# A change to a kernel

A Trainium2 kernel in Tile. Each change is traced through the code before it is run; then its result is given, and at the end why.

## The inputs

From the reference program:

~~~python
D_MODEL = 1024
BATCH = 1
SEQ = 512
DEPTH = 2
N_MIXERS = 2
EXPAND = 2
D_INNER = EXPAND * D_MODEL
CONV_WIDTH = 31
CONV_IN_PROJ = 3 * D_INNER
RET_HEADS = 4
RET_QK_DIM = D_MODEL // RET_HEADS
RET_V_DIM = D_INNER // RET_HEADS
RET_IN_PROJ = 2 * RET_HEADS * RET_QK_DIM + 2 * D_INNER
CHUNK = 128
ROPE_BASE = 10000.0
EPS = 1e-6
N_CONV_LAYERS = (DEPTH + 1) // 2
N_RET_LAYERS = DEPTH // 2
_first_inputs = first_inputs
_narrow_inputs = first_inputs
CTX_LEN = 256
GRID_W = 64
HEAD_DIM = 64
N_HEADS = 8
N_KV_HEADS = 2
GQA = N_HEADS // N_KV_HEADS
ATTN_WIDTH = N_HEADS * HEAD_DIM
KV_WIDTH = N_KV_HEADS * HEAD_DIM
WINDOW = 128
ATTN_BLOCK = 128
ATTN_SCALE = HEAD_DIM ** -0.5
CONV_WIDTH_2 = D_MODEL // 4
GM_WIDTH = D_MODEL // 4
GM_GROUPS = 4
GM_HEAD = GM_WIDTH // GM_GROUPS
MIX_WIDTH = ATTN_WIDTH + CONV_WIDTH_2 + GM_WIDTH
IN_WIDTH = ATTN_WIDTH + 2 * KV_WIDTH + 3 * CONV_WIDTH_2 + 2 * GM_WIDTH
N_GROUPS = 4
EXP_PER_GROUP = 8
TOP_K = 2
D_EXPERT = D_MODEL // 2
def setup_inputs(seed=0):
    out = dict(first_inputs(seed))
    for name, value in second_inputs(seed + 1).items():
        if name != "x":
            out[name + "_2"] = value
    return out
def setup_inputs(seed=0):
    import zlib
    import numpy as np
    out = dict(_drawn_inputs(seed))
    spreads = {}
    factors = {'attn_sink_2': 8.0, 'gm_bs_2': 8.0, 'b_rg_2': 5.139, 'b_re_2': 5.978}
    for name, (base, spread) in spreads.items():
        noise = np.random.default_rng([zlib.crc32(name.encode()), seed]).standard_normal(out[name].shape)
        drawn = base * np.exp(spread * noise) if base else spread * noise
        out[name] = __import__('jax').numpy.asarray(drawn.astype(out[name].dtype))
    for name, factor in factors.items():
        out[name] = (out[name] * factor).astype(out[name].dtype)
    return out
~~~

## The kernel

This version passes the check below. Parts that the changes do not touch are left out, as marked.

~~~python
import math
from collections import deque
from contextlib import ExitStack, contextmanager
import numpy as np
import concourse.bass as bass
import concourse.tile as tile
from concourse import mybir
from concourse._compat import with_exitstack
F32 = mybir.dt.float32
F32R = mybir.dt.float32r
BF16 = mybir.dt.bfloat16
I32 = mybir.dt.int32
# ... lines 13 to 17 left out
P = 128
D = 1024
S = 512
NT = S // P
KD = D // P
DI = 2048
KI = DI // P
TAPS = 31
RH = 4
EPS = 1e-6
HD = 64
NG, EPG = 4, 8
NE = NG * EPG
DEPTH = 3
# ... lines 32 to 38 stand in the diff
def const_arrays():
    c = {}
    c["ident"] = np.eye(P, dtype=np.float32)
    f = np.float32(10000.0) ** (-np.arange(P, dtype=np.float32) / np.float32(P))
    c["invf"] = f.astype(np.float32)[:, None]
    sel = np.zeros((P, 1), np.float32)
    sel[::32] = 1.0 / DI
    c["selmean"] = sel
    sel = np.zeros((P, 32), np.float32)
# ... lines 48 to 50 left out
    p = np.arange(P, dtype=np.float64)[:, None]
    n = np.arange(S, dtype=np.float64)[None, :]
    dec = []
    for h in range(RH):
        g = 1.0 - 2.0 ** (-5.0 - h)
        dec.append(np.where(n >= p, g ** np.maximum(n - p, 0.0), 0.0) / 16.0)
    c["dec"] = np.concatenate(dec, 1).astype(np.float32)
    dd = np.arange(P) % HD
    fr = (np.float32(10000.0) ** (-np.arange(16, dtype=np.float32) / np.float32(16))).astype(np.float32)
    t = np.arange(S)
    pos = np.where((dd < 32)[:, None], (t // 64)[None, :], (t % 64)[None, :]).astype(np.float32)
    ang = (pos * fr[dd % 16][:, None]).astype(np.float32).astype(np.float64)
    c["rcos"] = np.cos(ang).astype(np.float32)
    c["rsin"] = np.sin(ang).astype(np.float32)
    rot = np.zeros((P, P), np.float32)
# ... lines 66 to 71 left out
    i = np.arange(P)
    c["maskl"] = np.where(i[None, :] >= i[:, None], 0.0, -1e30).astype(np.float32)
    c["maskr"] = np.where(i[None, :] <= i[:, None], 0.0, -1e30).astype(np.float32)
    c["tri"] = (i[:, None] < i[None, :]).astype(np.float32)
    c["slot"] = np.tile((i % BS).astype(np.float32), (P, 1))
    c["slots"] = np.tile(i.astype(np.float32), (P, 1))
    e = np.arange(NE)[:, None]
    c["tab"] = np.tile((16 * e + np.arange(2)).reshape(-1).astype(np.float32), (P, 1))
# ... lines 80 to 86 stand in the diff
def const_layout():
    off, lay = 0, {}
    for k, a in const_arrays().items():
        lay[k] = (off, a.shape[1])
        off += a.shape[1]
    return lay, off
def const_pack():
    return np.ascontiguousarray(np.concatenate(list(const_arrays().values()), 1))
# ... lines 95 to 101 left out
class Net:
    GAIN, NP = 0.7, 13
    def __init__(self, ctx, tc, aps):
# ... lines 105 to 107 left out
        self.cp = ctx.enter_context(tc.tile_pool(name="cp", bufs=1))
        self.ps = ctx.enter_context(tc.tile_pool(name="ps", bufs=8, space=PSUM))
        self.dp = ctx.enter_context(tc.tile_pool(name="dp", bufs=1, space=DRAM))
        self.ring = ctx.enter_context(tc.tile_pool(name="ring", bufs=4))
        lay, w = const_layout()
        self.clay = lay
        self.small = ctx.enter_context(tc.tile_pool(name="small", bufs=1))
        self.x = self.cp.tile([P, NT, D], F32, name="x")
        for t in range(NT):
            nc.sync.dma_start(self.x[:, t], aps["x"][0, t * P:(t + 1) * P])
        self.ident = self.const("ident", self.cp)
# ... lines 119 to 126 stand in the diff
        self.pre = {}
    def nm(self, s):
        self.n += 1
        return f"{s}_{self.n}"
    def const(self, key, pool, queue=None):
        o, w = self.clay[key]
        t = pool.tile([P, w], F32, name=f"c_{key}")
        (queue or self.nc.scalar).dma_start(t, self.a["consts"][:, o:o + w])
        return t
    def bank(self):
        return self.ps.tile([P, 512], F32, tag="ps", name=self.nm("ps"))
    def wslot(self, pool=None, dt=F32):
        return (pool or self.ring).tile([P, 8, 512], dt, tag="w", name=self.nm("w"))
# ... lines 140 to 149 left out
    def rsqrt(self, v, n, eng=None):
        nc = self.nc
        eng = eng or nc.vector
        i = self.tmp.tile([P, n], I32, tag=f"rsi{n}", name=self.nm("rs"))
        h = self.tmp.tile([P, n], F32, tag=f"rsh{n}", name=self.nm("rs"))
        a = self.tmp.tile([P, n], F32, tag=f"rsa{n}", name=self.nm("rs"))
        nc.vector.tensor_scalar(i, v.bitcast(I32), 1, None, op0=ALU.logical_shift_right)
        nc.vector.tensor_scalar(i, i, -1.0, float(0x5F3759DF), op0=ALU.mult, op1=ALU.add)
# ... lines 158 to 168 left out
    def columns(self, vecs, pool, name):
# ... lines 170 to 178 left out
        nc.tensor.transpose(ps[:, :rows], r[:rows], self.ident[:rows, :rows])
# ... lines 180 to 182 left out
    def phase(self, name, pages):
# ... lines 184 to 187 left out
        st.callback(lambda old: self.__dict__.update(old), {k: self.__dict__.get(k) for k in ("tmp", "bc")})
        self.tmp = ent(self.tc.tile_pool(name="tmp_" + name, bufs=2))
        self.bc = ent(self.tc.tile_pool(name="bc_" + name, bufs=1))
# ... lines 191 to 193 left out
    def pieces(self, pool=None, first=None):
        left = [first] if first is not None else []
        def get(*shape):
# ... lines 197 to 201 left out
            return t.rearrange(f"p ({' '.join(names)}) -> p {' '.join(names)}", **dict(zip(names, shape)))
        return get
    def split(self, raw, dst=None):
        h, l = dst or (self.page("wh", F32R), self.page("wl", F32R))
        self.nc.scalar.copy(h, raw)
        self.nc.vector.tensor_tensor(l, raw, h.bitcast(F32), op=ALU.subtract)
        return h, l
    def rms_start(self, pool=None, slot=None):
        self.xn, self.xslot = {}, slot
# ... lines 211 to 215 left out
    def rms_T(self, gcol):
# ... lines 217 to 219 left out
        nc.vector.tensor_scalar(v, v, 1.0 / D, EPS, op0=ALU.mult, op1=ALU.add)
# ... lines 221 to 225 left out
        def make(k):
            ps = self.bank()
            c = (k % 4) * P
            for t in range(NT):
                nc.tensor.transpose(ps[:, t * P:(t + 1) * P], xn[t, k // 4][:, c:c + P], self.ident)
            h, l = self.page("hT", F32R), self.page("hT", F32R)
            nc.scalar.activation(h, ps, AF.Copy, scale=gcol[:, k:k + 1])
            nc.vector.scalar_tensor_tensor(l, ps, gcol[:, k:k + 1], h.bitcast(F32), op0=ALU.mult, op1=ALU.subtract)
            return h, l
        return Made(make)
    def mm3(self, out, sh, sl, mh, ml, first, last):
        mm = self.nc.tensor.matmul
        mm(out, lhsT=sh, rhs=mh, start=first, stop=False)
        mm(out, lhsT=sh, rhs=ml, start=False, stop=False)
        mm(out, lhsT=sl, rhs=mh, start=False, stop=last)
    def split_cols(self, w, k, js):
        nc, n = self.nc, len(js) * P
        raw = w[:, k].rearrange("p (q c) -> p q c", c=P)[:, js[0]:js[-1] + 1:js[1] - js[0]]
        if n <= 256:
            pg = self.page("w2", F32R)
# ... lines 246 to 250 left out
        nc.vector.tensor_tensor(view(l), raw, view(h).bitcast(F32), op=ALU.subtract)
# ... lines 252 to 257 left out
    def proj_cols(self, w, hT, done, groups=((0, 1), (2, 3)), then=None):
        cost = 0.06 + 0.54 * len(groups[0]) / 4
        for i, js in enumerate(groups):
            banks = [self.bank() for _ in js]
            for k in range(KD):
                hi, lo = hT(k)
                wh, wl = self.cols_parts(w, k, js)
                self.pre.pop((id(w), js, k))
                for n, b in enumerate(banks):
                    c = slice(n * P, (n + 1) * P)
                    self.mm3(b, wh[:, c], wl[:, c], hi, lo, k == 0, k == KD - 1)
# ... lines 269 to 274 left out
            for j, b in zip(js, banks):
                done(j, b)
    def proj_rows(self, parts, hT, banks, nk=KD, then=None):
        for k in range(nk):
            wh, wl = parts(k)
            hi, lo = hT(k)
            for t, b in enumerate(banks):
                s = slice(t * P, (t + 1) * P)
# ... lines 283 to 289 left out
    def load_w(self, src, pool=None):
        w = self.wslot(pool)
        self.nc.sync.dma_start(w, src.rearrange("(k p) f -> p k f", p=P))
        return w
    def out_proj(self, w, yT, after, between, late):
        nc = self.nc
        def parts(half):
            ws = [self.load_w(w[r * D:(r + 1) * D, half * 512:(half + 1) * 512]) for r in range(2)]
            def raw(k):
                if (half, k) == (1, 6):
# ... lines 300 to 305 left out
        for half in range(2):
            banks = [self.bank() for _ in range(NT)]
            self.proj_rows(pt[half], yT, banks, KI, None if half else pt[1])
            for t in range(NT):
                xs = self.x[:, t, half * 512:(half + 1) * 512]
                nc.vector.tensor_tensor(xs, xs, banks[t], op=ALU.add)
                after(t, half)
    def conv(self):
        nc, a = self.nc, self.a
        bc = self.bc
# ... lines 316 to 318 left out
        cols = self.columns([a["conv_norm"][0], a["conv_dw_b"][0], a["conv_ln_g"][0], a["conv_ln_b"][0],
                             a["ret_norm"][0]], self.cp, "cols")
# ... lines 321 to 326 left out
        dwT = bc.tile([P, KI, TAPS], F32, name="dwT")
        for q, dw in enumerate(dws):
            ps = self.bank()
            for i in range(4):
                nc.tensor.transpose(ps[:, i * 32:i * 32 + TAPS], dw[:TAPS, i * P:(i + 1) * P],
                                    self.ident[:TAPS, :TAPS])
            nc.vector.tensor_copy(dwT[:, q * 4:q * 4 + 4],
                                  ps[:, :128].rearrange("p (m k) -> p m k", k=32)[:, :, :TAPS])
        ones32 = bc.tile([P, 32], F32, name="ones32")
        nc.vector.memset(ones32, 1.0)
        selmean = self.const("selmean", bc, nc.gpsimd)
# ... lines 338 to 341 left out
        def statistics():
            for b, i in zip(sums, range(2)):
                for m, *r in squares:
                    g = m % 4
                    nc.tensor.matmul(b[32 * g:32 * g + 32], lhsT=ones32, rhs=r[i], start=m < 4, stop=m >= KI - 4,
                                     skip_group_check=True, tile_position=(0, 32 * g))
            squares.clear()
        def dwconv(m, u):
# ... lines 350 to 364 left out
            def last():
                c, sq = cs[m], self.page("sq")
# ... lines 367 to 373 left out
            aside = [(0.0, (lambda t=t: side(t))) for t in range(npool)]
# ... lines 375 to 396 left out
        def chunk(j):
# ... lines 398 to 400 left out
            for q, o in enumerate((1, 0)):
                src = w_in[:, o * DI + j * 256:o * DI + (j + 1) * 256]
# ... lines 403 to 424 left out
        part = [self.page("part") for _ in range(2)]
# ... lines 426 to 439 left out
        for q, src in enumerate((r, st[:, 0])):
# ... lines 441 to 509 left out
    def retention(self, cos, sin):
# ... lines 511 to 580 left out
                ss = self.tmp.tile([P, 1], F32, tag="vs", name=self.nm("vs"), bufs=4)
# ... lines 582 to 590 left out
        def finish(h, yT, then):
            for n in range(2):
                banks = [self.bank() for _ in range(NT)]
                self.proj_rows(wo(h)[n], yT, banks, 4, then if n else wo(h)[1])
                for t in range(NT):
                    xs = self.x[:, t, n * 512:(n + 1) * 512]
# ... lines 597 to 666 left out
    def scale_rows(self):
        g, b = self.vec(self.a["ln2_g_2"][0], self.spare[:2]), self.vec(self.a["ln2_b_2"][0], self.spare[2:])
        for h in range(2):
            for v in (g[h], b[h]):
                self.nc.gpsimd.tensor_scalar(v, v, ALPHA, None, op0=ALU.mult)
            for t in range(NT):
                xs = self.x[:, t, h * 512:(h + 1) * 512]
                self.nc.gpsimd.tensor_tensor(xs, xs, g[h], op=ALU.mult)
                self.nc.gpsimd.tensor_tensor(xs, xs, b[h], op=ALU.add)
    def vec(self, src, dst=None, queue=None):
# ... lines 677 to 707 left out
        self.ring2 = self.ctx.enter_context(self.tc.tile_pool(name="ring2", bufs=4))
# ... lines 709 to 736 left out
    def ada_load(self, n):
        for _ in range(min(n, len(self.ada_todo))):
            l, c = self.ada_todo.popleft()
            if c % 4 == 0:
# ... lines 741 to 743 left out
                src = self.a["b_ada_2"][l, c * 512:(c + 4) * 512].rearrange("(g f) -> g f", g=4)
# ... lines 745 to 752 left out
    def ada_chunk(self, l, c, w):
        nc, a = self.nc, self.a
        b = self.bank()
        for i in range(2):
            for g in range(4):
                k = 2 * g + i
                nc.tensor.matmul(b[32 * g:32 * g + 32], lhsT=self.cact[:, k], rhs=w[:, k], start=i == 0, stop=i == 1,
                                 skip_group_check=True, tile_position=(0, 32 * g))
        part = self.page("ada") if self.ada_slot is None else self.ada_slot[:, c % 4]
        nc.scalar.copy(part, b)
        self.ada_parts.append(part)
        if len(self.ada_parts) == 4:
# ... lines 765 to 768 left out
            for g in range(4):
                nc.tensor.matmul(b[32 * g:32 * g + 32], lhsT=self.selmod, rhs=self.ada_parts[g], start=True, stop=True,
                                 skip_group_check=True, tile_position=(0, 32 * g))
# ... lines 772 to 775 left out
    def bcast(self, src, pool=None, name="bcast", add=None):
# ... lines 777 to 801 left out
    def attn_consts(self, l):
        nc, bc, ld = self.nc, self.bc, self.ald
# ... lines 804 to 856 left out
    def attention(self, l, rows):
# ... lines 858 to 861 left out
        mm = nc.tensor.matmul
        lo64, hi64 = slice(0, HD), slice(HD, P)
        half = (lo64, hi64)
        nt = NT if last else NT + NC_
# ... lines 866 to 925 left out
        def gm_mix():
            for tp in range(nt // 2):
                b = self.bank()
                gv, gu = (d[tp].rearrange("p (t g d) -> p g t d", t=2, g=4) for d in (gvp, gup))
                bv = b.rearrange("p (g t d) -> p g t d", g=4, t=2)
# ... lines 931 to 1019 left out
        def values(src, n, dst):
# ... lines 1021 to 1023 left out
            for t in range(n // P):
                nc.tensor.transpose(b[:, t * P:(t + 1) * P], vT[:, t * P:(t + 1) * P], self.ident)
# ... lines 1026 to 1058 left out
        def cdone2(j, b):
            if j < 2:
                nc.scalar.copy(cc["c"][:, j * 256:(j + 1) * 256], b)
            else:
                c = slice((j - 2) * 256, (j - 1) * 256)
# ... lines 1064 to 1068 left out
        turned = []
        def done0(r, b):
            turned.append((r, rope(b)))
            if r % 2:
# ... lines 1073 to 1075 left out
                while turned:
                    r, t = turned.pop(0)
# ... lines 1078 to 1084 left out
        if not last:
            for n in range(NC_):
                units += [(qc, n, 0, 0, mixc, rp) for rp in range(2)]
            for rp in range(2):
                for i, m in enumerate(halves(L[:, 5 + rp])):
# ... lines 1090 to 1095 left out
        def scores(u, i):
            qs, n, lo, hi, _, rp = units[u]
            d, r, nl = st[u], 2 * rp + i, (hi - lo) * P
            tok = slice(n * P, (n + 1) * P)
            mx = small("mx", 2, 2)
            bl = {}
            for g in range(2 if nl else 0):
                b = bl[g] = self.bank()
                ks = slice(lo * P, hi * P)
                mm(b[:, :nl], lhsT=qs[r][g][:, tok], rhs=kk[g][:, ks], start=True, stop=False)
                marks = ([(0, "maskl")] if lo < n else []) + ([(nl - P, "maskr")] if hi > n + 1 else [])
                mm(b[:, :nl], lhsT=qs[r][g][:, tok], rhs=kl[g][:, ks], start=False, stop=not marks)
                for j, (o, m) in enumerate(marks):
                    mm(b[:, o:o + P], lhsT=self.identb, rhs=self.mask[m], start=False, stop=j == len(marks) - 1)
            b = self.bank()
            for g in range(2):
                c = slice(g * 256, (g + 1) * 256)
                mm(b[:, c], lhsT=qs[r][g][:, tok], rhs=kkc[g], start=True, stop=False)
                mm(b[:, c], lhsT=qs[r][g][:, tok], rhs=klc[g], start=False, stop=True)
# ... lines 1115 to 1120 left out
            def exponentials():
                pc = d["pc"][i] = pg("pc")
                for g in range(2):
                    bias = d["nm"][:, i, g:g + 1]
                    c = slice(g * 256, (g + 1) * 256)
# ... lines 1126 to 1140 left out
        def turn(u, j):
            d, nb = st[u], units[u][3] - units[u][2]
            b, t = self.bank(), pg("pT")
            for g in range(2):
                for i in range(2):
                    src = d["pl"][i, g][:, j * P:(j + 1) * P] if j < nb else \
                        d["pc"][i][:, g * 256 + (j - nb) * P:g * 256 + (j - nb + 1) * P]
                    nc.tensor.transpose(b[:, (2 * g + i) * P:(2 * g + i + 1) * P], src, self.ident)
            nc.vector.tensor_copy(t, b)
            return t
        def apply(u, j, t):
# ... lines 1152 to 1155 left out
            for g in range(2):
                vs = v[:, (lo + j) * P + g * HD:(lo + j) * P + (g + 1) * HD] if j < nb else \
                    vc[:, (j - nb) * P + g * HD:(j - nb) * P + (g + 1) * HD]
                mm(d["ob"][half[g], :256], lhsT=vs, rhs=t[:, g * 256:(g + 1) * 256], start=j == 0,
                   stop=j == nb + NC_ - 1, skip_group_check=True, tile_position=(0, g * HD))
        def finish(u):
            _, n, _, _, out, rp = units[u]
            d = st.pop(u)
            for i in range(2):
                c = slice(256 + i * P, 256 + (i + 1) * P)
                for g in range(2):
                    mm(d["ob"][half[g], c], lhsT=d["rs"][:, 2 * g + i:2 * g + i + 1].to_broadcast([P, HD]), rhs=self.ident, start=True, stop=True,
                       skip_group_check=True, tile_position=(0, g * HD))
# ... lines 1169 to 1182 left out
        for u in range(len(units)):
            nk = units[u][3] - units[u][2] + NC_
            more = u + 1 < len(units)
# ... lines 1186 to 1188 left out
            for j in range(nk):
                if j == o and more:
                    start(u + 1)
                    first = scores(u + 1, 0)
                ts.append(turn(u, j))
                if j == o + 1 and more:
                    first()
                    second = scores(u + 1, 1)
                if j == min(3, nk - 1) and more:
                    second()
                if j and more:
                    apply(u, j - 1, ts[j - 1])
            if not more:
                next(out)
            for j in range(nk - 1 if more else 0, nk):
                apply(u, j, ts[j])
            finish(u)
            if last:
# ... lines 1207 to 1210 left out
                if u >= 2:
                    next(vectors, None)
# ... lines 1213 to 1215 left out
            else:
# ... lines 1217 to 1220 left out
                next(vectors, None)
# ... lines 1222 to 1224 left out
            if u == len(units) - 2:
                deque(vectors)
                out = self.mix_out(l, mix, mixc)
                next(out)
        deque(out)
    def mod_vec(self, l, q, i):
        return self.mod[l][q, i * D:(i + 1) * D]
    def vectors(self, l):
        nc, a, bc = self.nc, self.a, self.bc
        qs = range(1 if l else 2)
        n = NG + NE
        self.ab = V = self.wslot(self.ring2)
        lg, lb = (self.vec(a[k][l], self.spare[2 * i:2 * i + 2], nc.gpsimd) for i, k in enumerate(("ln1_g_2", "ln1_b_2")))
# ... lines 1238 to 1251 left out
        for i, v in enumerate((a["ln1_g_2"][l], a["ln1_b_2"][l])):
            nc.gpsimd.dma_start(r[8 * i:8 * i + 8, :P], v.rearrange("(k p) -> k p", p=P))
        for q in qs:
            nc.gpsimd.dma_start(r[16 + 16 * q:32 + 16 * q, :P], self.mod[l][q, 3 * D:5 * D].rearrange("(k p) -> k p", p=P))
        weights = lambda: self.page("wr")[:, :8 * n].rearrange("p (k n) -> p k n", n=n)
        wr, (bias, tri) = weights(), (lambda t: (t[:, :n], t[:, n:n + P]))(self.page("rb"))
        nc.gpsimd.dma_start(wr[:, :, 0:NG], a["w_rg_2"][l].rearrange("(k p) f -> p k f", p=P))
        nc.gpsimd.dma_start(wr[:, :, NG:], a["w_re_2"][l].rearrange("(k p) f -> p k f", p=P))
# ... lines 1260 to 1266 stand in the diff
        o = self.clay["tri"][0]
        nc.gpsimd.dma_start(tri, a["consts"][:, o:o + P])
        yield
        m = 16 + 16 * len(qs)
        b = self.bank()
        nc.tensor.transpose(b[:, :m], r[:m, :P], self.ident[:m, :m])
        nc.vector.tensor_copy(c[:, :m], b[:, :m])
        self.wq, self.cr = [], bc.tile([P, len(qs), n], F32, name="cr")
        cb = self.bank()
        for q in qs:
# ... lines 1277 to 1281 left out
            for k in range(KD):
                nc.tensor.matmul(cb[:, q * n:(q + 1) * n], lhsT=sh[:, k:k + 1].to_broadcast([P, P]), rhs=wr[:, k],
                                 start=k == 0, stop=k == KD - 1)
# ... lines 1285 to 1294 left out
    def load_out(self, l, half, pool):
        c = slice(half * 512, (half + 1) * 512)
# ... lines 1297 to 1307 left out
    def norm_add(self, t, h, b, gain, tail):
        nc = self.nc
        o, xs = self.page("o"), self.rows(t)[:, h * 512:(h + 1) * 512]
        nc.vector.tensor_tensor(o, b, gain, op=ALU.mult)
        (nc.vector if tail else nc.gpsimd).tensor_tensor(xs, xs, o, op=ALU.add)
        nc.vector.bn_stats(self.nst[:, t, h], xs)
    def norm_apply(self, ts, tail=False, eng=None):
# ... lines 1315 to 1317 left out
        s = slice(ts[0], ts[-1] + 1)
# ... lines 1319 to 1325 left out
        for i, t in enumerate(ts):
            for h in range(2):
                xs = self.rows(t)[:, h * 512:(h + 1) * 512]
                if tail and h:
                    nc.vector.tensor_scalar(xs, xs, r[:, i:i + 1], nm[:, i:i + 1], op0=ALU.mult, op1=ALU.add)
                else:
                    nc.scalar.activation(xs, xs, AF.Identity, scale=r[:, i:i + 1], bias=nm[:, i:i + 1])
    def mix_out(self, l, mix, mixc):
        nc = self.nc
        last = l == 1
        nt = NT if last else NT + NC_
        groups = [(0, 1), (2, 3)] if last else [(4, 5), (0, 1), (2, 3)]
        self.wq_start(l)
        self.hxd = self.dp.tile([nt * P * 2, 512], F32, name=f"hxd{l}")
        hv = self.hxd.rearrange("(t p h) f -> t h p f", p=P, h=2)
        n = NG + NE
        PH, PL = (self.wslot(dt=F32R) for _ in range(2))
        def part(k):
            x = self.split(mix.pop(k), (PH[:, k], PL[:, k]))
            if last:
                return (x,)
            cp = self.page("cp", F32R)
            return x, self.split(mixc.pop(k), (cp[:, :256], cp[:, 256:]))
        parts = Made(part)
# ... lines 1350 to 1355 left out
        def product(ts, banks, w, ks):
            for k in ks:
                wh, wl = w(k)
                for t, b in zip(ts, banks):
                    h, lo = parts(k)[t // NT]
                    s = slice(t % NT * P, (t % NT + 1) * P)
                    self.mm3(b, h[:, s], lo[:, s], wh, wl, k == order[0], k == order[-1])
        def add(ts, banks, half, tail):
            for t, b in zip(ts, banks):
                self.norm_add(t, half, b, self.g1[t // NT][half], tail)
        def expert_rows(ts):
            for t in ts:
                for h in range(2):
                    A, B = self.ab[:, 4 * (t // NT) + h], self.ab[:, 4 * (t // NT) + 2 + h]
                    g, xs = self.page("h2"), self.rows(t)[:, h * 512:(h + 1) * 512]
                    nc.vector.tensor_tensor(g, xs, A, op=ALU.mult)
                    nc.gpsimd.tensor_tensor(g, g, B, op=ALU.add)
                    nc.sync.dma_start(hv[t, h], g)
        def router(ts):
            for t in ts:
                for h in range(2):
                    b, x = self.bank(), self.page("xT")
                    for k in range(4):
                        nc.tensor.transpose(b[:, k * P:(k + 1) * P],
                                            self.rows(t)[:, (4 * h + k) * P:(4 * h + k + 1) * P], self.ident)
# ... lines 1381 to 1385 left out
        ts = [t for g in groups for t in g]
# ... lines 1387 to 1397 left out
        for i, ts in enumerate(groups):
# ... lines 1399 to 1414 left out
    def expert_tile(self):
# ... lines 1416 to 1420 left out
        if m < 2:
            src = a[("w1_2", "w3_2")[m]][l, e].rearrange("(k p) f -> p k f", p=P)
            dst, k = w, 4
        else:
            src = a["w2_2"][l, e].rearrange("(k p) f -> p k f", p=P)
            dst, k = w.rearrange("p (k n) f -> p k (n f)", n=2), 2
        for i in range(2):
            s = slice(i * k, (i + 1) * k)
            ld = self.nc.sync.dma_start(dst[:, s], src[:, s])
            self.loads.append(ld.ins)
            if len(self.loads) > DEPTH:
                dep = mybir.DependencyInfo(mybir.DependencyClass.Sync, mybir.DependencyReason.DATA)
                self.tc.add_manual_dep(ld.ins, self.loads[-DEPTH-1].name, dep, reason="queue depth")
        self.wt[e, m] = w
    def wq_start(self, l):
        self.wq_ = deque((l, e, m) for e in ORDER for m in range(3))
        self.wn, self.wt, self.loads = 0, {}, []
    def moe(self, l):
        nt = NT if l else NT + NC_
        tok = nt * P
        self.yd = self.dp.tile([tok * 4, 512], F32, name=f"yd{l}")
        with self.phase(f"ex{l}", 0):
            self.experts(l, nt)
    def route(self, l, nt):
        nc, bc = self.nc, self.bc
        tok, n = nt * P, NG + NE
        gate, rev = self.gate, self.rc["rev"]
        small = self.pieces()
        tl = lambda k, *sh: small(*sh)
        bro = lambda v, *sh: v.to_broadcast([P, *sh])
        tt, ts = nc.vector.tensor_tensor, nc.vector.tensor_scalar
        lg = tl("lg", nt, n)
        b = self.logits[:, :nt * n].rearrange("p (t n) -> p t n", n=n)
        for q in range(1 if l else 2):
            t = slice(0, NT) if q == 0 else slice(NT, nt)
            tt(lg[:, t], b[:, t], bro(self.cr[:, q:q + 1], lg[:, t].shape[1], n), op=ALU.add)
        g, e = lg[:, :, 0:NG], lg[:, :, NG:].rearrange("p t (g i) -> p t g i", g=NG)
        def first_max(v, n, k):
            m, o, w = tl(k + "m", nt), tl(k + "o", nt, n), tl(k + "w", nt)
            nc.vector.tensor_reduce(m, v, axis=AX.X, op=ALU.max)
            tt(o, v, bro(m[:, :, None], nt, n), op=ALU.is_equal)
            tt(o, o, bro(rev[:, None, :n], nt, n), op=ALU.mult)
            nc.vector.tensor_reduce(w, o, axis=AX.X, op=ALU.max)
            tt(o, o, bro(w[:, :, None], nt, n), op=ALU.is_equal)
            return m, o
        gm, og = first_max(g, NG, "g")
        pick, es = tl("pick", nt, NG, EPG), tl("es", nt, EPG)
        tt(pick, e, bro(og[:, :, :, None], nt, NG, EPG), op=ALU.mult)
# ... lines 1469 to 1472 left out
        oh = tl("oh", 2, nt, NE)
        for k, o in enumerate((o1, o2)):
            tt(oh[:, k].rearrange("p t (g i) -> p t g i", g=NG), bro(og[:, :, :, None], nt, NG, EPG),
               bro(o[:, :, None, :], nt, NG, EPG), op=ALU.mult)
        sb = self.pgp.tile([P, 1024], BF16, tag="pg", name=self.nm("sb"))[:, :(nt + 1) * NE]
        sb = sb.rearrange("p (t e) -> p t e", e=NE)
        nc.vector.memset(sb[:, nt], 0.0)
        tt(sb[:, :nt], oh[:, 0], oh[:, 1], op=ALU.add)
        b = self.bank()[:, :(nt + 1) * NE].rearrange("p (t e) -> p t e", e=NE)
        nc.tensor.matmul(b, lhsT=self.trib, rhs=sb, start=True, stop=False)
        for u in range(nt):
            nc.tensor.matmul(b[:, u + 1:], lhsT=self.oneb, rhs=sb[:, u:u + 1].to_broadcast([P, nt - u, NE]), start=False,
                             stop=u == nt - 1)
        rank = tl("rank", nt, NE)
        tt(rank, b[:, :nt], bro(self.rc["ecol"][:, None, :], nt, NE), op=ALU.add)
        nc.vector.tensor_copy(self.cnt, b[:, nt])
        place = self.place[:, :2 * nt]
        for k in range(2):
            tt(oh[:, k], oh[:, k], rank, op=ALU.mult)
# ... lines 1492 to 1511 stand in the diff
        tt(ge, g, bro(gm[:, :, None], nt, NG), op=ALU.subtract)
        tt(m2, m2, m1, op=ALU.subtract)
        nc.scalar.activation(ge, ge, AF.Exp)
        nc.scalar.activation(m2, m2, AF.Exp)
        nc.vector.tensor_reduce(gs, ge, axis=AX.X, op=ALU.add)
        ts(m1, m2, 1.0, None, op0=ALU.add)
        tt(m1, m1, gs, op=ALU.mult)
        nc.vector.reciprocal(gate[:, :nt, 0], m1)
        tt(gate[:, :nt, 1], gate[:, :nt, 0], m2, op=ALU.mult)
    def split_place(self, n, size):
        nc = self.nc
        place = self.place[:, :n]
        col, low = (self.tmp.tile([P, n], F32, tag=k, name=self.nm(k), bufs=1) for k in ("scol", "slow"))
        magic = 12582912.0
        ts = nc.vector.tensor_scalar
        ts(col, place, 1.0 / size, -0.5 * (size - 1) / size, op0=ALU.mult, op1=ALU.add)
        ts(col, col, magic, magic, op0=ALU.add, op1=ALU.subtract)
        nc.vector.scalar_tensor_tensor(low, col, -float(size), place, op0=ALU.mult, op1=ALU.add)
        return col, low
    def slot_lists(self, nt):
        nc = self.nc
        fp = mybir.dt.float16
        n, w = 2 * nt, 2 * NE
        slots, tab, val = self.rc["slot"], self.rc["tab"], self.big["val"][:, :n]
        col, low = self.split_place(n, BS)
        b = self.bank()[:, :w]
        sa, va = (self.pgp.tile([P, 1024], fp, tag="pg", name=self.nm("sva"))[:, :n * m].rearrange(
            "p (i s) -> p i s", i=n) for m in (BS, w))
        bro = lambda v, m: v[:, :, None].to_broadcast([P, n, m])
        tt = nc.vector.tensor_tensor
        tt(sa, slots[:, None, :BS].to_broadcast([P, n, BS]), bro(low, BS), op=ALU.is_equal)
        tt(va, tab[:, None].to_broadcast([P, n, w]), bro(col, w), op=ALU.is_equal)
        tt(va, va, bro(val, w), op=ALU.mult)
        for i in range(n):
            for q in range(P // BS):
                nc.tensor.matmul(b[q * BS:(q + 1) * BS], lhsT=sa[:, i], rhs=va[:, i], start=i == 0, stop=i == n - 1,
                                 skip_group_check=True, tile_position=(0, q * BS))
        return b
    def experts(self, l, nt):
        nc, tc, bc = self.nc, self.tc, self.bc
# ... lines 1552 to 1562 stand in the diff
        def lists():
            n, w, fp = 2 * nt, NE * nt, mybir.dt.float16
            ts = nc.vector.tensor_scalar
            col, low = self.split_place(n, P)
            v = self.bank()[:, :w]
            for i in range(n):
                sa = tmp.tile([P, P], fp, tag="sa", name=self.nm("sa"))
                va = tmp.tile([P, w], fp, tag="va", name=self.nm("va"))
                ts(sa, slots, low[:, i:i + 1], val[:, i:i + 1], op0=ALU.is_equal, op1=ALU.mult)
                ts(va.rearrange("p (e i) -> p e i", e=NE), tabs, col[:, i:i + 1], None, op0=ALU.is_equal)
                yield
                mm(v, lhsT=sa, rhs=va, start=i == 0, stop=i == n - 1)
            m = bc.tile([P, w], F32, name="lm")
            ts(m, v, 0.5, 1e6, op0=ALU.is_lt, op1=ALU.mult)
            nc.vector.scalar_tensor_tensor(sw, v, -1.0, m, op0=ALU.add, op1=ALU.add)
            ts(m, v, tok + 0.5, -float(tok), op0=ALU.is_ge, op1=ALU.mult)
            nc.vector.tensor_tensor(m, v, m, op=ALU.add)
            ts(gw, m, -1.0, 0.0, op0=ALU.add, op1=ALU.max)
        def gather(x, src, idx):
            nc.gpsimd.indirect_dma_start(out=x, out_offset=None, in_=src,
                                         in_offset=bass.IndirectOffsetOnAxis(ap=idx, axis=0),
                                         bounds_check=src.shape[0] - 1, oob_is_err=False)
        def scatter(y, dst, idx):
            nc.gpsimd.indirect_dma_start(out=dst, out_offset=bass.IndirectOffsetOnAxis(ap=idx, axis=0), in_=y,
                                         in_offset=None, bounds_check=dst.shape[0] - 1, oob_is_err=False)
        def new(tag, n, bufs):
            return tmp.tile([P, n], F32, tag=tag, name=self.nm(tag), bufs=bufs)
        def flip(x, n):
            b = self.bank()
# ... lines 1592 to 1605 stand in the diff
            sT = new("sT", 256, 1)
            vcopy(sT, flip(s, 2))
            b = self.bank()
            for k in range(4):
                o = (k % 2) * P + (k // 2) * BS
                for c in range(2):
                    mm(b[c * BS:(c + 1) * BS], lhsT=sT[:, o:o + BS], rhs=w2[:, 2 * k + c], start=k == 0, stop=k == 3,
                       skip_group_check=True, tile_position=(0, c * BS))
# ... lines 1614 to 1648 stand in the diff
            sT = new("wsT", 512, 1)
            vcopy(sT, flip(s, 4))
            y = new("wy", D, 1)
            for c in range(2):
                b = self.bank()
                for k in range(4):
                    mm(b, lhsT=sT[:, k * P:(k + 1) * P], rhs=part(2, 2 * k + c), start=k == 0, stop=k == 3)
# ... lines 1656 to 1711 stand in the diff
        residual = self.residual(l, nt)
        for p, e in enumerate(ORDER):
            with tc.high_priority():
                fetch(p + AHEAD)
# ... lines 1716 to 1753 stand in the diff
            if p == NE - 3:
                self.combine_start(l, nt)
    def residual(self, l, nt):
        nc = self.nc
        vs = [self.tmp.tile([P, 512], F32, tag=f"res{i}", name=self.nm("res"), bufs=1) for i in range(2)]
        for h in range(2):
            for v, k in zip(vs, ("ln1_g_2", "ln1_b_2")):
                nc.sync.dma_start(v, self.a[k][l, h * 512:(h + 1) * 512].partition_broadcast(P))
            yield
            for v in vs:
                nc.vector.tensor_scalar(v, v, ALPHA, None, op0=ALU.mult)
            for t in range(nt):
                yield
                xs = self.rows(t)[:, h * 512:(h + 1) * 512]
                op = nc.vector.tensor_tensor(xs, xs, vs[0], op=ALU.mult)
                dep = mybir.DependencyInfo(mybir.DependencyClass.Sync, mybir.DependencyReason.DATA)
                self.tc.add_manual_dep(op.ins, self.turned.name, dep, reason="one tile with each expert")
                nc.vector.tensor_tensor(xs, xs, vs[1], op=ALU.add)
    def combine_start(self, l, nt):
# ... lines 1773 to 1779 left out
        for t in range(nt):
            for k in range(2):
                self.diag[t, k] = d = dv[:, (2 * t + k) * P:(2 * t + k + 1) * P]
                nc.vector.tensor_scalar(d, self.ident, self.gate[:, t, k:k + 1], None, op0=ALU.mult)
        if not l:
            c = self.wslot(self.ring2)
            self.attn_loads(1, self.pieces(first=c.rearrange("p a b -> p (a b)")), nc.sync)
    def combine(self, l):
        nc, a = self.nc, self.a
        last = l == 1
        nt = NT if last else NT + NC_
        yv = self.yd.rearrange("(k t p h) f -> k t p h f", p=P, k=2, h=2)
        self.norm_start(nt)
        ys = {}
        for t0 in range(0, nt, 2):
            y = self.wslot()
            for i in range(2):
                for k in range(2):
                    c = slice(4 * i + 2 * k, 4 * i + 2 * k + 2)
# ... lines 1799 to 1803 left out
        for t0 in range(0, nt, 2):
# ... lines 1805 to 1814 left out
            for t in ts if last else ():
                for h in range(2):
                    lg, lb = (v[h] for v in self.ln2)
                    xs = self.rows(t)[:, h * 512:(h + 1) * 512]
                    nc.vector.tensor_tensor(xs, xs, lg, op=ALU.mult)
                    (nc.vector if h else nc.gpsimd).tensor_tensor(xs, xs, lb, op=ALU.add)
                    nc.sync.dma_start(a["out"][0, t * P:(t + 1) * P, h * 512:(h + 1) * 512], xs)
INS = ["x", "positions", "conv_norm", "conv_w_in", "conv_dw_w", "conv_dw_b", "conv_ln_g", "conv_ln_b", "conv_w_out",
       "ret_norm", "ret_w_in", "ret_w_out", "final_norm", "c_2", "ctx_2", "c_ctx_2", "w_ada_2", "b_ada_2", "w_in_2",
       "conv_w_2", "attn_sink_2", "gm_ws_2", "gm_bs_2", "w_out_2", "ln1_g_2", "ln1_b_2", "w_rg_2", "b_rg_2",
       "w_re_2", "b_re_2", "w1_2", "w3_2", "w2_2", "ln2_g_2", "ln2_b_2"]
@with_exitstack
def tile_net(ctx, tc, *aps):
    names = INS + ["consts", "out"]
    Net(ctx, tc, dict(zip(names, aps))).run()
def kernel(**inputs):
# ... lines 1831 to 1834 left out
    for name, a in [(n, inputs[n]) for n in INS] + [("consts", const_pack())]:
        a = np.ascontiguousarray(a)
        arrays[f"in_{name}_dram"] = a
        args.append(nc.dram_tensor(f"in_{name}_dram", a.shape, mybir.dt.from_np(a.dtype), kind="ExternalInput").ap())
    args.append(nc.dram_tensor("out_0_dram", (1, S, D), F32, kind="ExternalOutput").ap())
# ... lines 1840 to 1843 left out
~~~

## The check

Each version is built for the chip and then run in the instruction-level simulator with its race detector on. The run must end, and the outputs must be finite and agree with the reference within bounds. A version can fail by a data race, a semaphore race, a deadlock, NaN or inf, wrong values, a read of memory that it has not written, or a refusal by the build. The simulator fills memory that was never written with NaN and refuses most reads of bytes that still belong to an earlier tile. Tile gives a tile its slot at its first write; tiles of one tag take their slots in the order in which the code first writes them, while other ready work may be reordered; a deadlock over slots is found when the kernel is built. The race detector takes semaphore waits and drains, with what follows from them, as order. Queue order serves between TensorE's matmuls and transposes, except in the row-tile case below; on another engine it does not order a compute instruction's write after an earlier compute instruction's read, whatever the distance. It also counts as data races, when nothing orders them, two engines on one PSUM bank and 32-partition quadrant, reads included; two matmuls from different row tiles of one tiling mode into one bank and quadrant; and two Pool instructions in which different Q7 cores both read or both write the same 16 partitions, the cores being counted from each operand's start partition. A wait on an engine's compute instruction covers its earlier compute instructions. Most reads of SBUF or PSUM bytes last written under another tensor's name are refused, padding included.

## Change 1, to the kernel above

~~~diff
--- before.py
+++ after.py
@@ -32,7 +32,6 @@
 PAGES = 23
 ORDER = [g * EPG + i for i in range(EPG) for g in range(NG)]
 BS = 64
-QS = 32
 NC_ = 2
 ALPHA = 4.0 ** 0.25
 FP16 = mybir.dt.float16
@@ -80,7 +79,6 @@
     c["tabs"] = np.tile((8 * e + np.arange(NT + NC_)).reshape(-1).astype(np.float32), (P, 1))
     c["val"] = (i[:, None] + 1 + P * np.arange(2 * (NT + NC_))).astype(np.float32)
     c["half"] = (i // BS).astype(np.float32)[:, None]
-    c["quart"] = np.stack([i // QS, i // QS - 4], 1).astype(np.float32)
     c["ecol"] = np.tile(1024.0 * np.arange(NE, dtype=np.float32), (P, 1))
     c["rev"] = np.tile(np.arange(8, 0, -1, dtype=np.float32), (P, 1))
     return c
@@ -119,8 +117,7 @@
         self.ctx_t = self.cp.tile([P, NC_, D], F32, name="ctx_t")
         self.gate = self.cp.tile([P, NT + NC_, 2], F32, name="gate")
         self.place = self.cp.tile([P, 2 * (NT + NC_)], F32, name="place")
-        self.lists = [self.cp.tile([P, 2 * NE], I32, name=f"list{k}") for k in range(2)]
-        self.quads = [self.cp.tile([P, NE], I32, name=f"quad{k}") for k in range(2)]
+        self.lists = self.cp.tile([P, NE], I32, name="list0"), self.cp.tile([P, 2 * NE], I32, name="list1")
         self.cnt = self.cp.tile([P, NE], I32, name="cnt")
         self.bg = deque()
         self.credit, self.gain = 0.0, 0.65
@@ -1260,7 +1257,7 @@
         nc.gpsimd.dma_start(bias[:, 0:NG], a["b_rg_2"][l].partition_broadcast(P))
         nc.gpsimd.dma_start(bias[:, NG:n], a["b_re_2"][l].partition_broadcast(P))
         self.rc, small = {}, self.pieces()
-        for k, w in (("slot", P), ("tab", 2 * NE), ("half", 1), ("quart", 2), ("ecol", NE), ("rev", 8)):
+        for k, w in (("slot", P), ("tab", 2 * NE), ("half", 1), ("ecol", NE), ("rev", 8)):
             o = self.clay[k][0]
             self.rc[k] = t = small(w)
             nc.gpsimd.dma_start(t, a["consts"][:, o:o + w])
@@ -1492,20 +1489,17 @@
         nc.vector.tensor_reduce(place, oh.rearrange("p k t e -> p (k t) e"), axis=AX.X, op=ALU.add)
         v = self.slot_lists(nt)
         half = self.rc["half"]
-        m, f = tl("lm", 2 * NE), tl("lf", 2 * NE)
-        ts(m, v, tok + 0.5, float(tok), op0=ALU.is_ge, op1=ALU.mult)
-        tt(f, v, m, op=ALU.subtract)
-        ts(f, f, -1.0, 0.0, op0=ALU.add, op1=ALU.max)
-        ts(self.lists[0], f, 2.0, half, op0=ALU.mult, op1=ALU.add)
+        m, f, u = tl("lm", 2 * NE), tl("lf", NE), tl("lu", NE)
+        first, second = (v.rearrange("p (e i) -> p e i", i=2)[:, :, i] for i in range(2))
+        nc.vector.tensor_copy(f, first)
+        tt(u, second, f, op=ALU.subtract)
+        nc.vector.scalar_tensor_tensor(f, u, half, f, op0=ALU.mult, op1=ALU.add)
+        ts(u, f, tok + 0.5, float(tok), op0=ALU.is_ge, op1=ALU.mult)
+        tt(u, f, u, op=ALU.subtract)
+        ts(f, f, 0.5, 1e6, op0=ALU.is_lt, op1=ALU.mult)
+        nc.vector.scalar_tensor_tensor(self.lists[0], u, -1.0, f, op0=ALU.add, op1=ALU.add)
         ts(m, v, 0.5, 1e6, op0=ALU.is_lt, op1=ALU.mult)
         tt(m, m, v, op=ALU.add)
-        b = self.bank()
-        for k, src in enumerate((f, m)):
-            first = src.rearrange("p (e i) -> p e i", i=2)[:, :, 0]
-            for q in range(P // QS):
-                nc.tensor.matmul(b[q * QS:(q + 1) * QS, k * NE:(k + 1) * NE], lhsT=self.ident[:, :QS], rhs=first,
-                                 start=True, stop=True, skip_group_check=True, tile_position=(0, q * QS))
-            ts(self.quads[k], b[:, k * NE:(k + 1) * NE], 4.0, self.rc["quart"][:, k:k + 1], op0=ALU.mult, op1=ALU.add)
         ts(m, m, -1.0, 2.0, op0=ALU.add, op1=ALU.mult)
         ts(self.lists[1], m, half, None, op0=ALU.add)
         ge, gs = tl("ge", nt, NG), tl("gs", nt)
@@ -1552,11 +1546,9 @@
         tmp = self.tmp
         tok, hxd, yd, cnt = nt * P, self.hxd, self.yd, self.cnt
         gidx, sidx = self.lists
-        gq, sq = self.quads
         mm = nc.tensor.matmul
         vcopy, acopy = nc.vector.tensor_copy, nc.scalar.copy
         hw, yw = (d.rearrange("(n h) f -> n (h f)", h=2) for d in (hxd, yd))
-        hq, yq = (d.rearrange("n (h f) -> (n h) f", h=2) for d in (hxd, yd))
         slots, val = self.big["slots"], self.big["val"][:, :2 * nt]
         tabs = self.big["tabs"].rearrange("p (e i) -> p e i", e=NE)[:, :, :nt]
         gw, sw = (bc.tile([P, NE * nt], I32, name=k) for k in ("gw", "sw"))
@@ -1592,14 +1584,16 @@
             for k in range(n):
                 nc.tensor.transpose(b[:, k * P:(k + 1) * P], x[:, k * P:(k + 1) * P], self.ident)
             return b[:, :n * P]
-        def narrow(xT, w1, w3, w2):
+        def narrow(xT, i, w1, w3, w2, aside=iter(())):
             hs = [self.bank(), self.bank()]
+            tok = slice(i * BS, (i + 1) * BS)
             for h, w in zip(hs, (w1, w3)):
                 for k in range(KD):
-                    o = (k % 4) * P + (k // 4) * BS
                     for c in range(2):
-                        mm(h[c * BS:(c + 1) * BS, 0:256], lhsT=xT[:, o:o + BS], rhs=w[:, k, c * 256:(c + 1) * 256],
+                        mm(h[c * BS:(c + 1) * BS, 0:256], lhsT=xT[:, k, tok], rhs=w[:, k, c * 256:(c + 1) * 256],
                            start=k == 0, stop=k == KD - 1, skip_group_check=True, tile_position=(0, c * BS))
+                    next(aside, None)
+            deque(aside, 0)
             s = new("s", 256, 1)
             nc.scalar.activation(s, hs[0][:, :256], AF.Silu)
             nc.vector.tensor_tensor(s, s, hs[1][:, :256], op=ALU.mult)
@@ -1614,35 +1608,11 @@
             y = new("y", 512, 2)
             acopy(y, b)
             return y
-        def slim(xT, w1, w3, w2):
-            hs = [self.bank(), self.bank()]
-            for h, w in zip(hs, (w1, w3)):
-                for k in range(KD):
-                    o = (k % 2) * P + (k // 2) * QS
-                    for c in range(4):
-                        mm(h[c * QS:(c + 1) * QS, 0:P], lhsT=xT[:, o:o + QS], rhs=w[:, k, c * P:(c + 1) * P],
-                           start=k == 0, stop=k == KD - 1, skip_group_check=True, tile_position=(0, c * QS))
-            s = new("s", 256, 1)[:, :P]
-            nc.scalar.activation(s, hs[0][:, :P], AF.Silu)
-            nc.vector.tensor_tensor(s, s, hs[1][:, :P], op=ALU.mult)
-            sT = new("sT", 256, 1)[:, :P]
-            vcopy(sT, flip(s, 1))
-            b = self.bank()
-            for k in range(4):
-                for c in range(4):
-                    mm(b[c * QS:(c + 1) * QS, 0:256], lhsT=sT[:, k * QS:(k + 1) * QS],
-                       rhs=w2[:, 2 * k + c // 2, (c % 2) * 256:(c % 2 + 1) * 256], start=k == 0, stop=k == 3,
-                       skip_group_check=True, tile_position=(0, c * QS))
-            y = new("y", 512, 2)[:, :256]
-            acopy(y, b[:, :256])
-            return y
-        def broad(xT, part, aside=iter(())):
+        def broad(xT, part):
             hs = [self.bank(), self.bank()]
             for m, h in enumerate(hs):
                 for k in range(KD):
                     mm(h, lhsT=xT[:, k * P:(k + 1) * P], rhs=part(m, k), start=k == 0, stop=k == KD - 1)
-                    next(aside, None)
-            deque(aside, 0)
             s = new("ws", 512, 1)
             nc.scalar.activation(s, hs[0], AF.Silu)
             nc.vector.tensor_tensor(s, s, hs[1], op=ALU.mult)
@@ -1656,56 +1626,33 @@
                 acopy(y[:, c * 512:(c + 1) * 512], b)
             return y
         def rows128(x, idx, part):
-            xT = new("wxT", D, 1)
+            xT = new("xT", D, 2)
             vcopy(xT[:, :512], flip(x[:, :512], 4))
             acopy(xT[:, 512:], flip(x[:, 512:], 4))
             scatter(broad(xT, part), yw, idx)
         col = lambda t, e, i, n: t[:, e * n + i:e * n + i + 1]
         AHEAD = 2
-        xs, xT, vs = {}, {}, {}
+        xg = [bc.tile([P, D], F32, name=f"xg{i}") for i in range(AHEAD + 1)]
+        for x in xg:
+            nc.gpsimd.memset(x, 0.0)
+        xT, vs = {}, {}
         def fetch(p):
             if p < NE:
                 e = ORDER[p]
-                xs[e] = [new(f"xg{q}", 512, AHEAD + 1) for q in range(2)]
                 vs[e] = nc.values_load(cnt[0:1, e:e + 1], min_val=0, max_val=tok)
-                if p < AHEAD:
-                    for i in range(2):
-                        gather(xs[e][i], hxd, col(gidx, e, i, 2))
-                else:
-                    with tc.If(vs[e] > QS) as cmp:
-                        gather(xs[e][0], hxd, col(gidx, e, 0, 2))
-                        with tc.If(vs[e] > BS):
-                            gather(xs[e][1], hxd, col(gidx, e, 1, 2))
-                    with cmp.Else():
-                        gather(xs[e][0][:, :256], hq, col(gq, e, 0, 1))
+                gather(xg[p % (AHEAD + 1)], hw, col(gidx, e, 0, 1))
         def prepare(p):
             if p < NE:
-                e = ORDER[p]
-                xT[e] = new("xT", 512, 2)
-                self.turned = vcopy(xT[e], flip(xs[e][0], 4)).ins
-        def merge(xa, xb):
-            both = new("wxT", D, 1)
-            bv = both.rearrange("p (h k q s) -> p q k h s", h=2, k=4, q=2)
-            bf = flip(xb, 4).rearrange("p (k h s) -> p k h s", k=4, h=2)
-            af = xa.rearrange("p (k h s) -> p k h s", k=4, h=2)
-            for h in range(2):
-                vcopy(bv[:, 0, :, h], af[:, :, h])
-                acopy(bv[:, 1, :, h], bf[:, :, h])
-            return both
+                x = xg[p % (AHEAD + 1)]
+                xT[p] = new("xT", D, 2)
+                acopy(xT[p][:, :512], flip(x[:, :512], 4))
+                self.turned = vcopy(xT[p][:, 512:], flip(x[:, 512:], 4)).ins
         def block(x, e, i, part):
             idx = [tmp.tile([P, 1], I32, tag=f"idx{k}", name=self.nm("idx")) for k in range(2)]
             for k in range(2):
                 vcopy(idx[k], (gw, sw)[k][:, bass.ds(e * nt + i, 1)])
             gather(x, hw, idx[0])
             rows128(x, idx[1], part)
-        def streamed(e):
-            def part(m, i):
-                k, c = (i, 0) if m < 2 else (i // 2, i % 2)
-                src = self.a[("w1_2", "w3_2", "w2_2")[m]][l, e]
-                t = new("y", 512, 2)
-                nc.sync.dma_start(t, src[k * P:(k + 1) * P, c * 512:(c + 1) * 512])
-                return t
-            return part
         for p in range(AHEAD):
             fetch(p)
         prepare(0)
@@ -1716,38 +1663,21 @@
             prepare(p + 1)
             w = [self.wt.pop((e, m)) for m in range(3)]
             part = lambda m, i, w=w: w[m][:, i]
-            v, xa, xb = vs.pop(e), xT.pop(e), xs.pop(e)[1]
-            if p == 0:
-                scatter(broad(merge(xa, xb), part, lists()), yw, col(sw, e, 0, nt))
-                many = v
-            else:
-                with tc.If(v > BS) as cmp:
-                    x2 = [new(f"wx{i}", D, 1) for i in range(2)]
-                    with tc.If(v > 2 * BS):
-                        for i in range(2):
-                            gather(x2[i], hw, col(gw, e, 1 + i, nt))
-                    scatter(broad(merge(xa, xb), part), yw, col(sw, e, 0, nt))
-                    with tc.If(v > 2 * BS):
-                        rows128(x2[0], col(sw, e, 1, nt), part)
-                        with tc.If(v > 4 * BS):
-                            rows128(x2[1], col(sw, e, 2, nt), part)
-                            with tc.If(v > 6 * BS):
-                                with tc.For_i(3, (v + 2 * BS - 1) // (2 * BS), 1) as i:
-                                    block(x2[0], e, i, part)
-                with cmp.Else():
-                    if p < AHEAD:
-                        scatter(narrow(xa, *w), yd, col(sidx, e, 0, 2))
-                    else:
-                        with tc.If(v > QS) as few:
-                            scatter(narrow(xa, *w), yd, col(sidx, e, 0, 2))
-                        with few.Else():
-                            scatter(slim(xa, *w), yq, col(sq, e, 0, 1))
-            if p == 1:
-                first = ORDER[0]
-                with tc.If(many > 2 * BS):
-                    x = new("wx0", D, 1)
-                    with tc.For_i(1, (many + 2 * BS - 1) // (2 * BS), 1) as i:
-                        block(x, first, i, streamed(first))
+            v, x = vs.pop(e), xT.pop(p).rearrange("p (k s) -> p k s", k=KD)
+            scatter(narrow(x, 0, *w, lists() if p == 0 else iter(())), yd, col(sidx, e, 0, 2))
+            with tc.If(v > BS, preferred_fallthrough_block=False):
+                x2 = [new(f"wx{i}", D, 1) for i in range(2)]
+                with tc.If(v > 2 * BS, preferred_fallthrough_block=False):
+                    for i in range(2):
+                        gather(x2[i], hw, col(gw, e, 1 + i, nt))
+                scatter(narrow(x, 1, *w), yd, col(sidx, e, 1, 2))
+                with tc.If(v > 2 * BS, preferred_fallthrough_block=False):
+                    rows128(x2[0], col(sw, e, 1, nt), part)
+                    with tc.If(v > 4 * BS, preferred_fallthrough_block=False):
+                        rows128(x2[1], col(sw, e, 2, nt), part)
+                        with tc.If(v > 6 * BS, preferred_fallthrough_block=False):
+                            with tc.For_i(3, (v + 2 * BS - 1) // (2 * BS), 1) as i:
+                                block(x2[0], e, i, part)
             while self.wq_ and self.wn < 3 * (p + 1) + 8:
                 self.expert_tile()
             next(residual, None)
~~~

### Trace

1. The diff, hunk by hunk.
   - `QS` and the constant `quart` go, so `consts` is 2 columns narrower.
   - `self.lists` becomes `[P, NE]` and `[P, 2*NE]`, both I32. `self.quads` goes.
   - `self.rc` drops `quart`.
   - `route` builds a whole-row gather list through `first`, `second`, `f`, `u`. One bank with its row-replicating matmuls goes.
   - `experts` drops `gq`, `sq`, `hq`, `yq`.
   - `narrow` takes `[P, 8, 128]`, an index `i` and `aside`. `slim`, `merge` and `streamed` go, and `broad` loses `aside`.
   - `rows128` uses tag `xT` (2 slots of 4 KiB) in place of `wxT`.
   - `xg` becomes three zeroed `bc` tiles, and `fetch` gathers whole rows without an If.
   - The main loop runs `narrow` unconditionally, then the nested Ifs.

2. Constants. `const_layout` and `const_pack` both derive from `const_arrays`, so offsets follow the removal. The printed users of `quart`, `QS` and `quads` are all removed. Pieces in `route` need 64+32+32 floats, against 64+64 before.

3. What does `v` hold? A place is `1024*e + rank`. With `BS` = 64, `col` = 16e + rank//64, and `tab` holds 16e and 16e+1. The matmul loop writes the same slots into partitions 0-63 and 64-127. So `v[p, 2e+i]` is the id+1 of rank 64i + p%64, or 0 if empty. For p=5, `half`=0 and f = first (rank 5). For p=70, `half`=1 and f = first + (second-first) = second, rank 64+6 = 70. Row p thus carries rank p, as `xg` needs.

4. Index values with tok = 768. Id+1 = 800: u = 768, then u = 32, f = 0, index 31. Empty: u = 0, f = 1e6, index 999999, beyond `src.shape[0]-1` = 767 and skipped by `oob_is_err=False`. `hw` has 1536/2 = 768 rows. All values are exact in fp32. The order matters: `u` finishes with `f` before `f` is overwritten, and it does.

5. Operand legality. `tensor_copy(f, first)` reads PSUM with a step of 2. `tt(u, second, f)` has one PSUM input. `scalar_tensor_tensor(f, u, half, f)` has three SBUF sources from partition 0, in place elementwise. `half` is `[P,1]` F32. The 1-input PSUM limit is kept, and all start in the same quadrant.

6. Are skipped rows ever unwritten? Each `xg` tile is fully written by `nc.gpsimd.memset(x, 0.0)` before its first gather. A later skipped row keeps zero or the row of expert p-3, finite and under the same tile name. The Trainium skill's DMA page says a dependent DMA must wait on completion. Here memset, gather and transpose are ordinary tile accesses, whose semaphores Tile generates. Rows without a token are dropped at the scatter, where `sidx` is about 2e6, above 3071.

7. Ring by hand. Startup fetches 0 and 1 into tiles 0 and 1, and `prepare(0)` reads tile 0. At p=0, fetch 2 uses tile 2 and prepare 1 reads tile 1. At p=1, fetch 3 rewrites tile 0, whose transposes were written in `prepare(0)`. At p=16, fetch 18 uses tile 0 and prepare 17 reads tile 2. At p=31 both guards `p < NE` stop. No tile is overwritten before its traced reader.

8. Layout in `narrow`. `flip(x[:, :512], 4)` puts feature chunk k at columns k*128, so `xT[:, k, 0:64]` is chunk k for ranks 0-63, and i=1 gives 64-127. Outputs go to partitions 0-63 and 64-127 as separate quadrants, K=128, so there are no different row tiles. The second stage keeps its old `o` layout. Column `sidx[:, 2e+i]` is 2*id + half, matching partition c*64+s with output half c.

9. `tok = slice(...)` inside `narrow`: could it break `lists`, which uses `tok + 0.5`? `lists` closes over the name in `experts`; the slice is local to `narrow`. For 12 items there are 12 yields and 16 `next` calls, so the tail runs at the thirteenth; `deque(aside, 0)` catches any rest. For l=1 there are 8 yields. `gw` and `sw` are thus written outside and before any If that reads them. The default `iter(())` is empty on every call.

10. Coverage by count. v=50: only `narrow(x,0)`. v=100: ranks 64-99 through `narrow(x,1)`. v=300: ranks 128-255 through `rows128(x2[0])` and 256-299 through `x2[1]`, since 300 > 256. v above 384: the loop starts at block 3. Expert 0 now takes the same path with its own loaded weights, which stay allocated until the If readers finish; `streamed` is not needed for that.

11. Banks. Outer `narrow` holds two `hs` banks and at p=0 the `lists` bank `v`; `flip(s, 2)` and the output add one each. Five at most here, plus the two flips of a prepare, against 8. Matmuls of `lists` interleave in another bank.

12. Space. `xg`: 3*4096 = 12288 bytes, against 2*3*2048 = 12288. `xT`: 2*4096 = 8192, against 4096 + 4096 for `xT` plus `wxT`. Lists shrink. There is no growth.

13. Slots of tag `xT`. At p, `xT[p]` and `xT[p+1]` fill both slots when the If begins. `rows128` asks for a third tile inside `If(v > 2*BS)`. Can it get one? The last reader of `xT[p]` is `narrow(x, 1, *w)`, written before `rows128` within the enclosing If. No reader of `xT[p]` follows it, so the dataflow has no cycle: the third tile takes the slot of `xT[p]`, while `xT[p+1]` stays for the next trip. This needs the release to depend on its accessors rather than on the end of the whole If; a release is made per tile from its accessors. That leaves a residual risk of a build deadlock, since this is a release inside a conditional of a tile taken outside it.

14. Tag `y`, 2 slots: the outer y's reader is its scatter outside, the inner y's is inside; neither waits on a later tile. `s` and `sT` are read before the next request. In the loop body, tiles follow released ones. `self.turned` is now the second copy, a VectorE instruction outside any If, so `residual` has a valid predecessor.

15. `preferred_fallthrough_block=False` names a branch layout preference; no printed line shows its acceptance, and nothing here rests on its effect.

16. Weighing. Indices, layouts, scatter coverage, initialised rows, space and legality close. The riskiest new access is the third `xT` tile in `rows128`; it closes on `scatter(narrow(x, 1, *w), ...)` being the final reader of `xT[p]` and standing before it. Failing that, the build would report a slot deadlock. The forecast is a pass.

Verdict before the run: it passes the check (chance of passing: 69 in 100).

### Result

The version deadlocked.

~~~text
DeadlockException: Deadlock detected!
Tile w_2145_11466 (needed by I-11467, InstDMACopy from kernel.py::1426) is waiting for a slot of tag 'w' of pool 'ring' (bufs=4); all of that tag's slots are held by w_1984_10470, w_2045_10850, w_2046_10853, w_2047_10856.
Tile w_2146_11469 (needed by I-11470, InstDMACopy from kernel.py::1426) is waiting for a slot of tag 'w' of pool 'ring2' (bufs=4); all of that tag's slots are held by w_1985_10473, w_2048_10859, w_2049_10862, w_2050_10865.
Tile xT_2110_11254 (needed by I-11187, BassTileConditionalBlock from kernel.py::1668) is waiting for a slot of tag 'xT' of pool 'tmp_ex0' (bufs=2); all of that tag's slots are held by xT_2061_11016, xT_2064_11046.
If the tiles on a line above must be live at the same time, raise bufs= for their tag or give some of them another tag.
  line 1770, in kernel: with tile.TileContext(nc) as tc:
~~~

## Trying a fix

Step 13 named this fault. `xT_2110_11254` is the tile of `rows128`, needed by the conditional block, while `xT_2061_11016` and `xT_2064_11046` hold both slots as `xT[0]` and `xT[1]`. The repair must take no `xT` slot there; transposing in place does so without growth.

~~~diff
--- before.py
+++ after.py
@@ -1627,8 +1627,7 @@
             return y
         def rows128(x, idx, part):
-            xT = new("xT", D, 2)
-            vcopy(xT[:, :512], flip(x[:, :512], 4))
-            acopy(xT[:, 512:], flip(x[:, 512:], 4))
-            scatter(broad(xT, part), yw, idx)
+            vcopy(x[:, :512], flip(x[:, :512], 4))
+            acopy(x[:, 512:], flip(x[:, 512:], 4))
+            scatter(broad(x, part), yw, idx)
         col = lambda t, e, i, n: t[:, e * n + i:e * n + i + 1]
         AHEAD = 2
~~~

Only `prepare` now asks for tag `xT`, outside any If, so two slots suffice. Each half passes through a PSUM bank before it is overwritten, and no later line needs the old rows. In the loop, `gather` refills all of `x2[0]`, since empty entries of `gw` name row 0. No space is added. The two `w` lines should be downstream of the stuck block. The risk is a fault that the build had not reached. A pass is expected. Chance of passing: 83 in 100.

The patched version passed the check.

The run confirms that the build orders every block and that the outputs agree; the patched version was not run on a chip. The patch cures the fault and keeps all of change 1 except the `xT` tile in `rows128`. It adds an order: the `gather` of `block` into `x2[0]` must now wait for the `broad` matmuls that read that tile, and not only for its transposes. Between trips of the loop, the barrier at the back edge gives that order anyway. "must take no `xT` slot there" leaves another cure than transposing in place: a separate tag would remove this deadlock too, for 4 KiB more per partition, and no run printed here shows whether that fits.

## Why change 1 failed

An If is scheduled as one discrete unit, as the type `BassTileConditionalBlock` in the message bears out. The slot of a tile taken outside the If, whose last reader stands inside the block, cannot be freed for that block. The kernel before the change was protected by a separate tag: `rows128` and `merge` used `wxT`, apart from the `xT` of `prepare`. The `w` lines likely follow, since the weight tiles of that expert are read in the stuck block too.

On a chip. The build stops while the instructions are being ordered, so no program exists and nothing reaches a chip.

The trace in hindsight. Step 13 went wrong. It counted correctly that "`xT[p]` and `xT[p+1]` fill both slots when the If begins", then closed with "the dataflow has no cycle: the third tile takes the slot of `xT[p]`". That assumed that a tile taken outside an If frees its slot between instructions inside it. The step named the residual risk, and step 16 still weighed it as less likely than a pass.

Step 12's total for `xT`, 8192 bytes, is right for this version, but it relied on the sharing that deadlocks. A separate 4 KiB tag would make it 12288; the patched version keeps 8192 by transposing in place. Step 10's coverage by count holds, but in the failing version it runs through an If that cannot be scheduled. Step 6 is too narrow in saying that a skipped row keeps "zero or the row of expert p-3": where expert p-3 skipped that row too, it keeps the row of a still earlier expert. That row is finite and dropped at the scatter all the same.

To carry over. When a tile first written inside a `tc.If` shares its tag with tiles used outside, add the tiles of that tag live at the If's entry to all those first written inside, nested Ifs included. A sum within the tag's `bufs` leaves room for them all. A tile taken outside the If whose last reader is in the If frees no slot for the block itself.
